# Start-up of the kernel: splitting of the first two weight units, scaling of the first input tile, and an early activation-table touch

A Trainium2 kernel in raw Bass, reviewed for correctness before it was run.

## The reference

~~~python
import math
import jax, jax.numpy as jnp
from jax import lax
import numpy as np
D_MODEL = 1024
BATCH = 1
SEQ = 512
DEPTH = 1
NSA_HEADS = 16
NSA_KV_GROUPS = 4
NSA_Q_PER_GROUP = NSA_HEADS // NSA_KV_GROUPS
NSA_HEAD_DIM = 64
CMP_BLOCK = 32
CMP_STRIDE = 16
CMP_HIDDEN = 4 * NSA_HEAD_DIM
SEL_BLOCK = 64
SEL_TOPK = 8
WINDOW = 512
Q_BLOCK = 64
SSM_D_INNER = 2 * D_MODEL
SSM_HEAD_DIM = 64
SSM_HEADS = SSM_D_INNER // SSM_HEAD_DIM
SSM_GROUPS = 4
SSM_STATE = 128
SSM_CONV = 4
SSM_CHUNK = 128
FFN_HIDDEN = 2816
FFN_CONV = 3
Q_W = NSA_HEADS * NSA_HEAD_DIM
KV_W = NSA_KV_GROUPS * NSA_HEAD_DIM
NSA_GATE_W = 3 * NSA_HEADS
SSM_BC_W = SSM_GROUPS * SSM_STATE
SSM_XBC_W = SSM_D_INNER + 2 * SSM_BC_W
IN_SIZES = (Q_W, KV_W, KV_W, KV_W, KV_W, KV_W, KV_W, NSA_GATE_W, SSM_D_INNER, SSM_XBC_W, SSM_HEADS, D_MODEL, D_MODEL)
IN_W = Q_W + 6 * KV_W + NSA_GATE_W + SSM_D_INNER + SSM_XBC_W + SSM_HEADS + 2 * D_MODEL
EPS = 1e-6
NEG_INF = -1e30
kernel_name = 'hybrid_nsa_ssd_convglu_block'
def rms_norm(x, w):
    xf = x.astype(jnp.float32)
    y = xf * lax.rsqrt(jnp.mean(xf * xf, axis=-1, keepdims=True) + EPS)
    return (y * w.astype(jnp.float32)).astype(x.dtype)
def causal_depthwise_conv(x, w, b):
    width = w.shape[0]
    y = lax.conv_general_dilated(x, w[:, None, :].astype(x.dtype), window_strides=(1,),
                                 padding=[(width - 1, 0)], dimension_numbers=('NWC', 'WIO', 'NWC'),
                                 feature_group_count=x.shape[-1])
    return y + b.astype(x.dtype)
def split_columns(u, sizes):
    return jnp.split(u, np.cumsum(sizes)[:-1].tolist(), axis=-1)
def alibi_slopes():
    h = jnp.arange(1, NSA_HEADS + 1, dtype=jnp.float32)
    return jnp.exp2(-8.0 * h / NSA_HEADS).reshape(NSA_KV_GROUPS, NSA_Q_PER_GROUP)
def masked_softmax(s, mask):
    return jax.nn.softmax(jnp.where(mask, s, NEG_INF), axis=-1)
def compress_blocks(kv, tok_idx, pe, w1, w2):
    blk = kv[:, tok_idx] + pe[None, None, :, None, :].astype(kv.dtype)
    b, nc = blk.shape[:2]
    flat = jnp.transpose(blk, (0, 1, 3, 2, 4)).reshape(b, nc, NSA_KV_GROUPS, CMP_BLOCK * NSA_HEAD_DIM)
    return jax.nn.silu(flat @ w1) @ w2
def nsa_mixer(q, k_cmp, v_cmp, k_sel, v_sel, k_win, v_win, g_branch,
              q_gain, k_gain, pe_k, pe_v, wk1, wk2, wv1, wv2):
    b, s = q.shape[:2]
    G, R, dh = NSA_KV_GROUPS, NSA_Q_PER_GROUP, NSA_HEAD_DIM
    f32 = jnp.float32
    q = rms_norm(q.reshape(b, s, G, R, dh), q_gain) * (dh ** -0.5)
    q = jnp.transpose(q, (0, 2, 3, 1, 4))
    def kv_heads(u):
        return u.reshape(b, s, G, dh)
    nc = (s - CMP_BLOCK) // CMP_STRIDE + 1
    cmp_start = jnp.arange(nc) * CMP_STRIDE
    tok_idx = cmp_start[:, None] + jnp.arange(CMP_BLOCK)[None, :]
    cmp_end = cmp_start + CMP_BLOCK - 1
    kc = rms_norm(compress_blocks(kv_heads(k_cmp), tok_idx, pe_k, wk1, wk2), k_gain[0]).transpose(0, 2, 1, 3)
    vc = compress_blocks(kv_heads(v_cmp), tok_idx, pe_v, wv1, wv2).transpose(0, 2, 1, 3)
    nb = s // SEL_BLOCK
    n_sel = min(SEL_TOPK, nb)
    ks = rms_norm(kv_heads(k_sel), k_gain[1]).transpose(0, 2, 1, 3).reshape(b, G, nb, SEL_BLOCK, dh)
    vs = kv_heads(v_sel).transpose(0, 2, 1, 3).reshape(b, G, nb, SEL_BLOCK, dh)
    blk_start = jnp.arange(nb) * SEL_BLOCK
    overlap = ((cmp_start[:, None] <= blk_start[None, :] + SEL_BLOCK - 1)
               & (cmp_end[:, None] >= blk_start[None, :])).astype(f32)
    pad = ((0, 0), (0, 0), (WINDOW, 0), (0, 0))
    kw = jnp.pad(rms_norm(kv_heads(k_win), k_gain[2]).transpose(0, 2, 1, 3), pad)
    vw = jnp.pad(kv_heads(v_win).transpose(0, 2, 1, 3), pad)
    slopes = alibi_slopes()[None, :, :, None, None]
    nqb = s // Q_BLOCK
    q_blocks = jnp.moveaxis(q.reshape(b, G, R, nqb, Q_BLOCK, dh), 3, 0)
    gates = jax.nn.sigmoid(g_branch.astype(f32)).reshape(b, nqb, Q_BLOCK, G, R, 3)
    g_blocks = jnp.transpose(gates, (1, 0, 3, 4, 2, 5))
    bi = jnp.arange(b)[:, None, None, None]
    gi = jnp.arange(G)[None, :, None, None]
    def attend_block(args):
        qb, gb, i = args
        start = i * Q_BLOCK
        t = start + jnp.arange(Q_BLOCK)
        s_c = jnp.einsum('bgrqd,bgcd->bgrqc', qb, kc).astype(f32)
        d_c = t[:, None] - cmp_end[None, :]
        vis_c = d_c >= 0
        p_c = masked_softmax(s_c - slopes * d_c, vis_c) * jnp.any(vis_c, axis=-1, keepdims=True)
        o_c = jnp.einsum('bgrqc,bgcd->bgrqd', p_c.astype(vc.dtype), vc)
        imp = jnp.einsum('bgrqc,cj->bgqj', p_c, overlap)
        cur = t // SEL_BLOCK
        j = jnp.arange(nb)[None, :]
        forced = (j == 0) | (j == cur[:, None]) | (j == cur[:, None] - 1)
        causal_blk = j * SEL_BLOCK <= t[:, None]
        score = jnp.where(forced, jnp.inf, jnp.where(causal_blk, imp, -jnp.inf))
        _, idx = lax.top_k(score, n_sel)
        k_g = ks[bi, gi, idx].reshape(b, G, Q_BLOCK, n_sel * SEL_BLOCK, dh)
        v_g = vs[bi, gi, idx].reshape(b, G, Q_BLOCK, n_sel * SEL_BLOCK, dh)
        pos = (idx[..., None] * SEL_BLOCK + jnp.arange(SEL_BLOCK)).reshape(b, G, Q_BLOCK, n_sel * SEL_BLOCK)
        d_s = (t[:, None] - pos)[:, :, None]
        s_s = jnp.einsum('bgrqd,bgqkd->bgrqk', qb, k_g).astype(f32)
        p_s = masked_softmax(s_s - slopes * d_s, d_s >= 0)
        o_s = jnp.einsum('bgrqk,bgqkd->bgrqd', p_s.astype(v_g.dtype), v_g)
        k_w = lax.dynamic_slice_in_dim(kw, start, Q_BLOCK + WINDOW, axis=2)
        v_w = lax.dynamic_slice_in_dim(vw, start, Q_BLOCK + WINDOW, axis=2)
        pos_w = start - WINDOW + jnp.arange(Q_BLOCK + WINDOW)
        d_w = t[:, None] - pos_w[None, :]
        vis_w = (d_w >= 0) & (d_w < WINDOW) & (pos_w[None, :] >= 0)
        s_w = jnp.einsum('bgrqd,bgkd->bgrqk', qb, k_w).astype(f32)
        p_w = masked_softmax(s_w - slopes * d_w, vis_w)
        o_w = jnp.einsum('bgrqk,bgkd->bgrqd', p_w.astype(v_w.dtype), v_w)
        return gb[..., 0:1] * o_c + gb[..., 1:2] * o_s + gb[..., 2:3] * o_w
    o = lax.map(attend_block, (q_blocks, g_blocks, jnp.arange(nqb)))
    return jnp.transpose(o, (1, 0, 4, 2, 3, 5)).reshape(b, s, NSA_HEADS * dh).astype(v_cmp.dtype)
def segsum(a):
    n = a.shape[-1]
    a_rep = jnp.broadcast_to(a[..., :, None], a.shape + (n,))
    a_rep = jnp.where(jnp.tril(jnp.ones((n, n), bool), -1), a_rep, 0.0)
    seg = jnp.cumsum(a_rep, axis=-2)
    return jnp.where(jnp.tril(jnp.ones((n, n), bool), 0), seg, -jnp.inf)
def ssd_chunked(x, dt, a, bm, cm):
    b, s = x.shape[:2]
    nc, L, G, E = s // SSM_CHUNK, SSM_CHUNK, SSM_GROUPS, SSM_HEADS // SSM_GROUPS
    f32 = jnp.float32
    x = x.reshape(b, nc, L, G, E, SSM_HEAD_DIM).astype(f32)
    dt = dt.reshape(b, nc, L, G, E)
    xdt = x * dt[..., None]
    a_dt = jnp.transpose(dt * a.reshape(G, E), (0, 3, 4, 1, 2))
    bm = bm.reshape(b, nc, L, G, SSM_STATE).astype(f32)
    cm = cm.reshape(b, nc, L, G, SSM_STATE).astype(f32)
    a_cum = jnp.cumsum(a_dt, axis=-1)
    decay_mat = jnp.exp(segsum(a_dt))
    cb = jnp.einsum('bclgn,bcsgn->bgcls', cm, bm)
    y_diag = jnp.einsum('bgecls,bcsgep->bclgep', cb[:, :, None] * decay_mat, xdt)
    decay_states = jnp.exp(a_cum[..., -1:] - a_cum)
    states = jnp.einsum('bclgn,bgecl,bclgep->bcgepn', bm, decay_states, xdt)
    chunk_decay = jnp.exp(a_cum[..., -1])
    def step(h, inp):
        st, dec = inp
        return dec[..., None, None] * h + st, h
    h0 = jnp.zeros((b, G, E, SSM_HEAD_DIM, SSM_STATE), f32)
    _, prev = lax.scan(step, h0, (jnp.moveaxis(states, 1, 0), jnp.moveaxis(chunk_decay, 3, 0)))
    prev = jnp.moveaxis(prev, 0, 1)
    y_off = jnp.einsum('bclgn,bcgepn,bgecl->bclgep', cm, prev, jnp.exp(a_cum))
    return (y_diag + y_off).reshape(b, s, SSM_HEADS, SSM_HEAD_DIM)
def ssd_mixer(z, xbc, dt_raw, conv_w, conv_b, dt_bias, a_log, d_skip, norm_w):
    b, s = z.shape[:2]
    f32 = jnp.float32
    xbc = jax.nn.silu(causal_depthwise_conv(xbc, conv_w, conv_b))
    xs, bm, cm = split_columns(xbc, (SSM_D_INNER, SSM_BC_W, SSM_BC_W))
    xs = xs.reshape(b, s, SSM_HEADS, SSM_HEAD_DIM)
    bm = bm.reshape(b, s, SSM_GROUPS, SSM_STATE)
    cm = cm.reshape(b, s, SSM_GROUPS, SSM_STATE)
    dt = jax.nn.softplus(dt_raw.astype(f32) + dt_bias.astype(f32))
    a = -jnp.exp(a_log.astype(f32))
    y = ssd_chunked(xs, dt, a, bm, cm) + d_skip.astype(f32)[:, None] * xs.astype(f32)
    y = y.reshape(b, s, SSM_D_INNER) * jax.nn.silu(z.astype(f32))
    yg = y.reshape(b, s, SSM_GROUPS, SSM_D_INNER // SSM_GROUPS)
    yg = yg * lax.rsqrt(jnp.mean(yg * yg, axis=-1, keepdims=True) + EPS)
    return (yg.reshape(b, s, SSM_D_INNER) * norm_w.astype(f32)).astype(z.dtype)
def conv_glu_ffn(h, w_up, conv_w, conv_b, w_down):
    u = causal_depthwise_conv(h @ w_up, conv_w, conv_b)
    gate, val = jnp.split(u, 2, axis=-1)
    return (jax.nn.silu(gate) * val) @ w_down
def setup_inputs(seed: int = 0) -> dict:
    key = jax.random.key(seed)
    k = jax.random.split(key, 32)
    f32 = jnp.float32
    L = DEPTH
    dh = NSA_HEAD_DIM
    def nrm(kk, shape, scale):
        return jax.random.normal(kk, shape, f32) * scale
    dt0 = jnp.exp(jax.random.uniform(k[14], (L, SSM_HEADS), f32, math.log(1e-3), math.log(1e-1)))
    return {
        'x': nrm(k[0], (BATCH, SEQ, D_MODEL), 1.0),
        'norm1_w': 1.0 + nrm(k[1], (L, D_MODEL), 0.02),
        'w_in': nrm(k[2], (L, D_MODEL, IN_W), D_MODEL ** -0.5),
        'nsa_q_gain': 1.0 + nrm(k[3], (L, dh), 0.02),
        'nsa_k_gain': 1.0 + nrm(k[4], (L, 3, dh), 0.02),
        'cmp_pe_k': nrm(k[5], (L, CMP_BLOCK, dh), 0.02),
        'cmp_pe_v': nrm(k[6], (L, CMP_BLOCK, dh), 0.02),
        'cmp_wk1': nrm(k[7], (L, CMP_BLOCK * dh, CMP_HIDDEN), (CMP_BLOCK * dh) ** -0.5),
        'cmp_wk2': nrm(k[8], (L, CMP_HIDDEN, dh), CMP_HIDDEN ** -0.5),
        'cmp_wv1': nrm(k[9], (L, CMP_BLOCK * dh, CMP_HIDDEN), (CMP_BLOCK * dh) ** -0.5),
        'cmp_wv2': nrm(k[10], (L, CMP_HIDDEN, dh), CMP_HIDDEN ** -0.5),
        'ssm_conv_w': nrm(k[11], (L, SSM_CONV, SSM_XBC_W), SSM_CONV ** -0.5),
        'ssm_conv_b': nrm(k[12], (L, SSM_XBC_W), 0.01),
        'ssm_dt_bias': dt0 + jnp.log(-jnp.expm1(-dt0)),
        'ssm_a_log': jnp.log(jax.random.uniform(k[13], (L, SSM_HEADS), f32, 1.0, 16.0)),
        'ssm_d': 1.0 + nrm(k[15], (L, SSM_HEADS), 0.01),
        'ssm_norm_w': 1.0 + nrm(k[16], (L, SSM_D_INNER), 0.02),
        'w_proj_a': nrm(k[17], (L, Q_W, D_MODEL), Q_W ** -0.5),
        'w_proj_b': nrm(k[18], (L, SSM_D_INNER, D_MODEL), SSM_D_INNER ** -0.5),
        'w_out': nrm(k[19], (L, D_MODEL, D_MODEL), D_MODEL ** -0.5),
        'norm2_w': 1.0 + nrm(k[20], (L, D_MODEL), 0.02),
        'ffn_w_up': nrm(k[21], (L, D_MODEL, 2 * FFN_HIDDEN), D_MODEL ** -0.5),
        'ffn_conv_w': nrm(k[22], (L, FFN_CONV, 2 * FFN_HIDDEN), FFN_CONV ** -0.5),
        'ffn_conv_b': nrm(k[23], (L, 2 * FFN_HIDDEN), 0.01),
        'ffn_w_down': nrm(k[24], (L, FFN_HIDDEN, D_MODEL), FFN_HIDDEN ** -0.5),
    }
def reference(x, norm1_w, w_in, nsa_q_gain, nsa_k_gain, cmp_pe_k, cmp_pe_v, cmp_wk1, cmp_wk2,
              cmp_wv1, cmp_wv2, ssm_conv_w, ssm_conv_b, ssm_dt_bias, ssm_a_log, ssm_d, ssm_norm_w,
              w_proj_a, w_proj_b, w_out, norm2_w, ffn_w_up, ffn_conv_w, ffn_conv_b, ffn_w_down):
    for layer in range(DEPTH):
        h = rms_norm(x, norm1_w[layer])
        (q, k_c, v_c, k_s, v_s, k_w, v_w, g_nsa, z, xbc, dt_raw,
         gate_a, gate_b) = split_columns(h @ w_in[layer], IN_SIZES)
        y_a = nsa_mixer(q, k_c, v_c, k_s, v_s, k_w, v_w, g_nsa, nsa_q_gain[layer], nsa_k_gain[layer],
                        cmp_pe_k[layer], cmp_pe_v[layer], cmp_wk1[layer], cmp_wk2[layer],
                        cmp_wv1[layer], cmp_wv2[layer])
        y_b = ssd_mixer(z, xbc, dt_raw, ssm_conv_w[layer], ssm_conv_b[layer], ssm_dt_bias[layer],
                        ssm_a_log[layer], ssm_d[layer], ssm_norm_w[layer])
        merged = jax.nn.sigmoid(gate_a) * (y_a @ w_proj_a[layer]) + jax.nn.sigmoid(gate_b) * (y_b @ w_proj_b[layer])
        x = x + merged @ w_out[layer]
        x = x + conv_glu_ffn(rms_norm(x, norm2_w[layer]), ffn_w_up[layer], ffn_conv_w[layer],
                             ffn_conv_b[layer], ffn_w_down[layer])
    return x
_drawn_inputs = setup_inputs
def setup_inputs(seed=0):
    import zlib
    import numpy as np
    out = dict(_drawn_inputs(seed))
    spreads = {}
    factors = {'norm1_w': 3.089,
     'nsa_q_gain': 8.0,
     'nsa_k_gain': 8.0,
     'cmp_pe_k': 8.0,
     'cmp_pe_v': 31.114,
     'ssm_conv_b': 7.769,
     'ssm_d': 64.0,
     'ssm_norm_w': 5.524,
     'norm2_w': 4.363,
     'ffn_conv_b': 8.0}
    for name, (base, spread) in spreads.items():
        noise = np.random.default_rng([zlib.crc32(name.encode()), seed]).standard_normal(out[name].shape)
        drawn = base * np.exp(spread * noise) if base else spread * noise
        out[name] = __import__('jax').numpy.asarray(drawn.astype(out[name].dtype))
    for name, factor in factors.items():
        out[name] = (out[name] * factor).astype(out[name].dtype)
    return out
~~~

## The kernel before

This version passed the check below.

Parts that the change does not touch are left out, as marked.

~~~python
from contextlib import ExitStack
import concourse.bass as bass
from concourse import mybir
F32 = mybir.dt.float32
F32R = mybir.dt.float32r
I32 = mybir.dt.int32
ALU = mybir.AluOpType
ACT = mybir.ActivationFunctionType
AX = mybir.AxisListType
ds = bass.ds
P = 128
T = 512
NT = T // P
D = 1024
KD = D // P
G = 4
R = 4
DH = 64
NH = G * R
NC = (T - 32) // 16 + 1
NW = 32 * G - 1
SH = 32
SE = SH // G
SD = 2048
F = 2816
FB = F // P
SLOTS = 4
EPS = 1e-6
NEG = -1e30
C_Q, C_KC, C_VC, C_KS, C_VS, C_KW, C_VW = 0, 1024, 1280, 1536, 1792, 2048, 2304
C_GATE, C_Z, C_X = 2560, 2608, 4656
C_B, C_C = C_X + SD, C_X + SD + 512
C_DT, C_GA, C_GB = 7728, 7760, 8784
CW, CB_, QG, KG = 0, 96, 120, 121
FW01, PEK, PEV = 0, 88, 104
FW2, FBI, N1, N2, SN = 0, 44, 88, 96, 104
PRE_BLOCKS = 13
GROUP_BLOCKS = 14
GATE_BLOCKS = 2 * KD
EARLY_GATES = 8
U_GRP = B_GRP = PRE_BLOCKS
U_GAT = B_GAT = PRE_BLOCKS + G * GROUP_BLOCKS
U_MRG = B_MRG = U_GAT + GATE_BLOCKS - EARLY_GATES
U_OUT, B_OUT = U_MRG + 3 * KD, B_MRG + 2 * KD
U_UP, B_UP = U_OUT + KD, B_OUT
U_DN, B_DN = U_UP + 2 * FB, B_UP + 2 * FB
UNITS = U_DN + FB
OB, OC, OQ, OZ, OX = 0, 1, 2, 6, 10
X0_UNITS = (7, 10, 11, 12)
PAIRS = {5, 8} | {U_GRP + GROUP_BLOCKS * g + o for g in range(G) for o in ((OQ, OQ + 2, OZ, OZ + 2) if g < G - 1 else (OZ, OZ + 2))}
# ... lines 51 to 65 left out
def program(nc, io, out, spill):
    with ExitStack() as ctx:
        def sb(name, shape, dt=F32, c=ctx):
            return c.enter_context(nc.sbuf_tensor(name, shape, dt))
        def bank(name):
            return ctx.enter_context(nc.psum_tensor(name, [P, 512], F32))
        def sem(name):
            return ctx.enter_context(nc.semaphore(name))
# ... lines 74 to 149 left out
        WID = 1280
# ... lines 151 to 159 left out
        piece_b = sb("piece_b", [P, 2 * WID], c=ph1)
        pT = [sb(f"pT_{n}", [P, WID], F32R, ph1) for n in ("hi", "lo")]
        pcT = [sb(f"pcT_{n}", [P, T], F32R, ph1) for n in ("heads01", "heads23")]
        xd = [sq[:, c, :, :].rearrange("p i n -> p (i n)") for c in range(2)] + [xcx[:, 2, :], xcx[:, 3, :]]
# ... lines 164 to 183 left out
        sg = sb("sg", [P, GATE_BLOCKS - EARLY_GATES, T], c=ph2)
        yT = [sb("yT_hi", [P, 24, T], F32R, ph2), sb("yT_lo", [P, 24, T], F32R, ph2)]
        mT = hT
        pj = sb("pj", [P, 2, T], c=ph2)
        ph2.close()
        ph12.close()
        ph3 = ExitStack()
        h2T = [sb("h2T_hi", [P, KD, T], F32R, ph3), sb("h2T_lo", [P, KD, T], F32R, ph3)]
        x1 = sb("x1", [P, NT, D], c=ph3)
        xres = sb("xres", [P, NT, D], c=ph3)
        otile = [sb(f"otile{i}", [P, D // 2], c=ph3) for i in range(NT)]
        u_rw = sb("u_raw", [P, 2 * T], c=ph3)
        u_raw = [u_rw[:, T * i:T * (i + 1)] for i in range(2)]
        u_c = [sb(f"u_c{i}", [P, T], c=ph3) for i in range(2)]
        u_a = sb("u_a", [P, T], c=ph3)
        rcol = sb("rcol", [P, NT, P], c=ph3)
        rrow = sb("rrow", [P, T], c=ph3)
        aT = [sb("aT_hi", [P, FB, T], F32R, ph3), sb("aT_lo", [P, FB, T], F32R, ph3)]
        ph3.close()
        gb = [bank("g0"), bank("g1")]
        tb = [bank("t0"), bank("t1")]
        s0, s1, s2, ob = bank("s0"), bank("s1"), bank("s2"), bank("ob")
        w_loaded = [sem("w_loaded0"), sem("w_loaded1")]
        w_hi, w_lo, mm_done, g_rel = sem("w_hi"), sem("w_lo"), sem("mm_done"), sem("g_rel")
        x_loaded = [sem(f"x_loaded{i}") for i in range(NT)]
        n_loaded, pc_fill, pc_copied = sem("n_loaded"), sem("pc_fill"), sem("pc_copied")
        p_loaded, c_loaded, cst_ready, pe_added = (sem(n) for n in ("p_loaded", "c_loaded", "cst_ready", "pe_added"))
        const_ready, prow_zero = sem("const_ready"), sem("prow_zero")
        t_fill, t_rel = sem("t_fill"), sem("t_rel")
        act_seq, dve_seq, pool_seq = sem("act_seq"), sem("dve_seq"), sem("pool_seq")
        x_rstd, sumsq, xT_fill, h_hi, h_lo = (sem(n) for n in ("x_rstd", "sumsq", "xT_fill", "h_hi", "h_lo"))
        xn_ready = [sem(f"xn_ready{i}") for i in range(NT)]
        sp_in, sp_exp, sp_u, sp_ln, ea_log, adt_ready = (sem(n) for n in (
            "sp_in", "sp_exp", "sp_u", "sp_ln", "ea_log", "adt_ready"))
        hid_ready, kc_ready, gates_ready = (sem(n) for n in ("hid_ready", "kc_ready", "gates_ready"))
        r_hi, r_lo, kcs_hi = sem("r_hi"), sem("r_lo"), sem("kcs_hi")
        tokn_ready, gcopy_ready, vcg_ready = sem("tokn_ready"), sem("gcopy_ready"), sem("vcg_ready")
        v_hi, v_lo, pT_hi, pcT_hi = (sem(n) for n in ("v_hi", "v_lo", "pT_hi_done", "pcT_hi_done"))
        o_half, o_fold, hb_ready, cb_ready = sem("o_half"), sem("o_fold"), sem("hb_ready"), sem("cb_ready")
        c_fill, c_rel, tap_done, xd_ready = sem("c_fill"), sem("c_rel"), sem("tap_done"), sem("xd_ready")
        s_fill, s_rel, c_sub, c_exp, pc_ready = (sem(n) for n in (
            "s_fill", "s_rel", "c_sub", "c_exp", "pc_ready"))
        p_exp, p_ready, pv_done = sem("p_exp"), sem("p_ready"), sem("pv_done")
        y_ready, z_ready = sem("y_ready"), sem("z_ready")
        o_stored, z_stored = [sem("o_stored0"), sem("o_stored1")], sem("z_stored")
        conv_done, xc_ready = sem("conv_done"), sem("xc_ready")
        am_ready, seg_fill, seg_exp, m_ready, ymm = (sem(n) for n in (
            "am_ready", "seg_fill", "seg_exp", "m_ready", "ymm"))
        am_lo, adt_split, qk_rooted, pcT_lo = sem("am_lo"), sem("adt_split"), sem("qk_rooted"), sem("pcT_lo")
        xdt_made, sq_summed = sem("xdt_made"), sem("sq_summed")
        xdt_ready, state_ready, yz_ready, ysq_done, yn_rstd, yn_ready = (sem(n) for n in (
            "xdt_ready", "state_ready", "yz_ready", "ysq_done", "yn_rstd", "yn_ready"))
        bar = [sem("phase1_over"), sem("phase2_over")]
        y_loaded = [sem(f"y_loaded{i}") for i in range(6)]
        yT_hi, yT_lo, xr_loaded = sem("yT_hi_done"), sem("yT_lo_done"), sem("xr_loaded")
# ... lines 239 to 245 left out
        TP, TG = 7, 55
        SG = 8 * 3 + 1
        K_BACK, K_CS, K_Y, K_CMP, K_XZ, K_BT, K_ST, K_YO = 0, 4, 5, 17, 43, 47, 49, 52
        K_UNIT = [9, 13, 19, 23, 27, 31, 35, 39]
# ... lines 250 to 253 left out
        HEADS = ((0, QG), (2, KG + 1), (3, KG + 2), (1, QG))
        CONVS = (0, 1, 2, 3, 4, 5)
# ... lines 256 to 298 left out
        def _(sp):
            def load(u, parts):
                if u >= 2:
                    sp.wait_ge(w_lo, u - 1)
                for dst, src in parts:
                    sp.dma_start(dst, src).then_inc(w_loaded[u % 2], 16)
            def halves(u, w):
                v, dst = w.rearrange("(k p) n -> p k n", p=P), wraw[u % 2]
# ... lines 307 to 312 left out
            for i in range(NT):
                sp.dma_start(xt[:, i, :], x_v[:, i, :]).then_inc(x_loaded[i], 16)
            sides(0, w_in_cols(C_GATE, 48), 48, w_in_cols(C_DT, 80), 80)
            halves(1, w_in_cols(C_KC))
            sp.wait_ge(prow_zero, 1)
            for slot in range(2):
                for r0, src, n in rows_of(slot):
# ... lines 320 to 389 left out
            def wide_load(u, w, kq, h):
                v = w[2 * P * kq:2 * P * (kq + 1), D // 2 * h:D // 2 * (h + 1)].rearrange("(k p) n -> p k n", p=P)
                load(u, [(wide(wraw[u % 2])[:, kk, :], v[:, kk, :]) for kk in range(2)])
            def out_unit(q):
                wide_load(U_OUT + q, io["w_out"][0], q % 4, q // 4)
# ... lines 395 to 425 left out
                sp.wait_ge(out_done[i], 48 if i == NT - 1 else 32)
        CONSTS = 7
        @block.gpsimd
        def _(pool):
            seq = Count(pool, pool_seq)
            for tile in (ident[:, :],):
                seq.done(nc.gpsimd.memset(tile, 0.0))
            for tile in (tri_le[:, :], gt[:, :], anyvis[:, :]):
                seq.done(nc.gpsimd.memset(tile, 1.0))
            seq.done(nc.gpsimd.iota(negdist[:, :], [[1, T]], base=P - T, channel_multiplier=-1,
                                    allow_small_or_imprecise_dtypes=True))
            seq.done(nc.gpsimd.iota(negdist_c[:, :, :], [[-P, NT], [16, NC]], base=31, channel_multiplier=-1,
                                    allow_small_or_imprecise_dtypes=True))
            seq.fence()
            nc.gpsimd.affine_select(out=ident[:, :], in_=ident[:, :], compare_op=ALU.not_equal, fill=1.0, base=0,
                                    pattern=[[-1, P]], channel_multiplier=1).then_inc(const_ready, 1)
            nc.gpsimd.affine_select(out=tri_le[:, :], in_=tri_le[:, :], compare_op=ALU.is_ge, fill=0.0, base=0,
                                    pattern=[[1, P]], channel_multiplier=-1).then_inc(const_ready, 1)
            nc.gpsimd.affine_select(out=gt[:, :], in_=gt[:, :], compare_op=ALU.is_gt, fill=0.0, base=0,
                                    pattern=[[-1, P]], channel_multiplier=1).then_inc(const_ready, 1)
            nc.gpsimd.memset(ones[:, :], 1.0).then_inc(const_ready, 1)
            nc.gpsimd.affine_select(out=negdist[:, :], in_=negdist[:, :], compare_op=ALU.is_ge, fill=NEG, base=T - P,
                                    pattern=[[-1, T]], channel_multiplier=1).then_inc(const_ready, 1)
            nc.gpsimd.affine_select(out=negdist_c[:, :, :], in_=negdist_c[:, :, :], compare_op=ALU.is_ge, fill=NEG,
                                    base=-31, pattern=[[P, NT], [-16, NC]], channel_multiplier=1).then_inc(const_ready, 1)
            nc.gpsimd.affine_select(out=anyvis[:, :], in_=anyvis[:, :], compare_op=ALU.is_ge, fill=0.0,
                                    base=-31, pattern=[[P, NT]], channel_multiplier=1).then_inc(const_ready, 1)
            pool.wait_ge(w_hi, 2)
            pool.wait_ge(w_lo, 1)
            nc.gpsimd.tensor_tensor(wlo[1][:, :, :], wraw[1][:, :, :], whi[1][:, :, :].bitcast(F32),
                                    ALU.subtract).then_inc(w_lo, 1)
            pool.wait_ge(adt_split, 1)
            pool.wait_ge(const_ready, CONSTS)
            pool.wait_ge(c_loaded, 80)
            for g in range(G):
                def skip(c):
                    pool.wait_ge(xdt_made, g * 4 + (c + 1))
                    nc.gpsimd.tensor_tensor(xd[c].rearrange("p (e d) -> p e d", e=SE), xd[c].rearrange(
                        "p (e d) -> p e d", e=SE), drow[:, 2, g * SE:(g + 1) * SE].unsqueeze(2).broadcast_to(
                            (P, SE, DH)), ALU.mult).then_inc(xd_ready, 1)
                for k in range(8):
                    if g or k >= 2:
                        pool.wait_ge(seg_fill, g * 8 + (k - 1))
                    if k == 0:
                        pool.wait_ge(c_rel, g + 1)
                    if k >= 2 and k % 2 == 0:
                        skip(k // 2 - 1)
                    nc.gpsimd.tensor_tensor(amask_hi[k % 2][:, :, :], tri_le[:, :].unsqueeze(1).broadcast_to((P, 4, P)),
                                            adtr[:, 0, k // 2, g * SE + 4 * (k % 2):g * SE + 4 * (k % 2) + 4].bitcast(
                                                F32).unsqueeze(2).broadcast_to((P, 4, P)), ALU.mult).then_inc(am_ready, 1)
                skip(3)
                if g < G - 1:
                    pool.wait_ge(qk_rooted, g + 2)
                    pool.wait_ge(state_ready, g * 3 + 3)
                    q_norm(nc.gpsimd, 0, 0)
                    k_norm(nc.gpsimd, 1, 2)
                    pool.wait_ge(t_fill, tau_of(g, K_YO + 1) + 1)
                    k_norm(nc.gpsimd, 2, 3)
                    q_norm(nc.gpsimd, 3, 1)
        @block.tensor
        def _(pe):
# ... lines 487 to 495 left out
            def ktile(par, slot, kk, movs, k, last):
                hi, lo = movs[0][:, k, :], movs[1][:, k, :]
                w, wl = whi[slot][:, kk, :], wlo[slot][:, kk, :]
                nc.tensor.matmul(gb[par][:, :], w, hi, start=k == 0, stop=False)
                nc.tensor.matmul(gb[par][:, :], w, lo, start=False, stop=False)
                return nc.tensor.matmul(gb[par][:, :], wl, hi, start=False, stop=last)
            def gemm(B, par, units, movs, between=None, rows_ready=(0, 0)):
                pe.wait_ge(g_rel, B - 1) if (not isinstance(B, int) or B >= 2) else None
                total = sum(n for _, n in units)
                k = 0
                for q, (u, n) in enumerate(units):
                    pe.wait_ge(w_lo, u + 1)
                    if rows_ready[q]:
                        pe.wait_ge(yT_lo, rows_ready[q])
# ... lines 510 to 515 left out
            def backs(e, g):
# ... lines 517 to 519 left out
                transposes(tau, par, [(tb[par][:, P * i:P * (i + 1)], tokn[e][:, i, :]) for i in range(NT)])
            def half_pair(u, h, between=None):
                pe.wait_ge(g_rel, u - 1)
                first = u - h
                pe.wait_ge(w_lo, first + 2)
                sl = slot_of(first)
                for t in range(2):
# ... lines 527 to 536 left out
            def start():
# ... lines 538 to 547 left out
                for i in (0, 1, 3, 2):
                    pe.wait_ge(xn_ready[i], 1)
                    for k in range(KD - 1):
                        columns(k, (i,))
                pe.wait_ge(w_lo, 1)
                for k in range(KD):
                    pe.wait_ge(h_lo, k + 1)
# ... lines 555 to 562 left out
                gemm(1, 1, [(1, 8)], hT)
            def block_of(u, between=None):
                gemm(u, u % 2, [(u, 8)], hT, between)
            pe.wait_ge(const_ready, CONSTS)
            for _ in range(32):
                nc.tensor.transpose(gb[0][:, 0:P], ident[:, :], ident[:, :])
# ... lines 569 to 797 left out
            def wide_unit(u, rows, k0, banks, first, last, acc):
                pe.wait_ge(w_lo, u + 1)
                w, wl = wide(whi[slot_of(u)]), wide(wlo[slot_of(u)])
                for i in range(NT):
                    for kk in range(2):
                        hi, lo = (t[:, k0 + kk, P * i:P * (i + 1)] for t in rows)
                        start, stop = first and kk == 0, last and kk == 1
                        nc.tensor.matmul(banks[i][:, :], hi, w[:, kk, :], start=start, stop=False)
                        nc.tensor.matmul(banks[i][:, :], hi, wl[:, kk, :], start=False, stop=False)
                        ins = nc.tensor.matmul(banks[i][:, :], lo, w[:, kk, :], start=False, stop=stop)
                    if last and i < NT - 1:
# ... lines 809 to 831 left out
            pe.wait_ge(x1_ready, NT + 1)
            pe.wait_ge(w_lo, U_UP + 1)
            for k in range(KD):
                if k == 3:
# ... lines 836 to 846 left out
                    ins = nc.tensor.matmul(tb[0][:, P * i:P * (i + 1)], rcol[:, i, :], ident[:, :], start=True, stop=True)
                ins.then_inc(rrow_fill, 1)
            gemm(B_UP + 1, (B_UP + 1) % 2, [(U_UP + 1, 8)], h2T, {5: rstd_row})
            for j in range(1, FB):
                for q in range(2):
                    gemm(j * 2 + (B_UP + q), (B_UP + q) % 2, [(j * 2 + (U_UP + q), 8)], h2T)
            for q in range(FB):
                h, kq = q // (FB // 2), q % (FB // 2)
                if h == 0:
                    pe.wait_ge(a_lo, 2 * kq + 2)
                if q == FB // 2:
                    pe.wait_ge(g_rel, B_DN)
                wide_unit(U_DN + q, aT, 2 * kq, tok_banks[h], kq == 0, kq == FB // 2 - 1, o_acc)
        @block.scalar
        def _(act):
            seq = Count(act, act_seq)
            def hi(u):
                if done_for_slot(u):
                    act.wait_ge(mm_done, done_for_slot(u))
                act.wait_ge(w_loaded[u % 2], 32 * (u // 2 + 1))
                nc.scalar.activation(whi[slot_of(u)][:, :, :], wraw[u % 2][:, :, :], ACT.Copy).then_inc(w_hi, 1)
            def t_wait(tau):
                act.wait_ge(t_fill, tau + 1)
            def h_high(k):
                act.wait_ge(xT_fill, k + 1)
                nc.scalar.activation(hT[0][:, k, :], xT_banks[k][:, :], ACT.Copy,
                                     scale=pcol[:, 2, N1 + k:N1 + k + 1]).then_inc(h_hi, 1)
            act.wait_ge(prow_zero, 1)
            for r0, src, n in rows_of(2):
                act.dma_start(prow[r0:r0 + n, 2, :], src).then_inc(n_loaded, 16)
            for i in range(NT):
                act.wait_ge(x_loaded[i], 16)
                if i:
                    act.wait_ge(sumsq, i)
                nc.scalar.activation(sqj[:, :], xt[:, i, :], ACT.Square, accum_out=stat[:, i:i + 1]).then_inc(sumsq, 1)
            def x_scale(i):
                act.wait_ge(x_rstd, 1 + i // 2)
                nc.scalar.activation(xt[:, i, :], xt[:, i, :], ACT.Copy, scale=rstd[:, i:i + 1]).then_inc(xn_ready[i], 1)
            x_scale(1)
            t_wait(0)
            nc.scalar.activation(pcol[:, 2, :], tb[0][:, 0:P], ACT.Copy).then_inc(t_rel, 1)
            hi(0)
            x_scale(2)
            hi(1)
            act.wait_ge(t_rel, 1)
            for k in range(KD):
                h_high(k)
            act.wait_ge(pc_fill, 1)
            nc.scalar.activation(pcol[:, 0:2, :], s0[:, 0:256].rearrange("p (q n) -> p q n", q=2), ACT.Copy).then_inc(pc_copied, 1)
            act.wait_ge(pc_copied, 1)
            act.wait_ge(p_loaded, 16 * 11)
            nc.scalar.activation(spt[5][:, 0, :], drow[:, 1, :], ACT.Exp).then_inc(ea_log, 1)
            hi(2)
            act.wait_ge(mm_done, 1)
            nc.scalar.activation(small[:, :], gb[0][:, :], ACT.Copy).then_inc(g_rel, 1)
            hi(3)
            def stack_tokens(b):
                act.wait_ge(mm_done, b + 1)
                q, blk = (b - 1) // 2, (b - 1) % 2
                src = gb[b % 2]
                for half in range(2):
                    rows_ = src[DH * half:DH * (half + 1), :]
                    gg = 2 * blk + half
                    nc.scalar.activation(cst[q][0:DH, gg, :], rows_[:, 0:T:2], ACT.Copy).then_inc(cst_ready, 1)
                    ins_ = nc.scalar.activation(cst[q][DH:P, gg, :], rows_[:, 1:T:2], ACT.Copy)
                    if half == 0:
                        ins_.then_inc(cst_ready, 1)
                ins_.then_inc(g_rel, 1)
            def evac_x(g, q, following=True):
                u = x_unit(g, q)
                act.wait_ge(mm_done, u + 1)
# ... lines 918 to 920 left out
                if following:
                    hi(u + 3)
            def first_tap(g, q):
                col = conv_col(g, q)
# ... lines 925 to 927 left out
            def evac_tokens(u, h, keys):
# ... lines 929 to 932 left out
                if keys:
                    ins_ = nc.scalar.activation(sq_k[:, :, 2 * h:2 * h + 2, :], src[:, :, :, 0:DH], ACT.Square)
                else:
                    ins_ = nc.scalar.activation(sq[:, :, 2 * h:2 * h + 2, :], src, ACT.Square)
                ins_.then_inc(g_rel, 1)
                hi(u + 3)
            stack_tokens(1)
            hi(4)
            t_wait(1)
            seq.done(nc.scalar.activation(gates[:, :, :], tb[1][:, :].rearrange("p (i n) -> p i n", i=NT)[:, :, 0:48],
# ... lines 943 to 945 left out
            for b in range(2, 5):
                stack_tokens(b)
                hi(b + 3)
            act.wait_ge(sp_in, 1)
            nc.scalar.activation(spt[1][:, :, :], spt[1][:, :, :], ACT.Exp).then_inc(sp_exp, 1)
# ... lines 951 to 986 left out
            def y_square(g, c):
                act.wait_ge(yz_ready, g * 4 + (c + 1))
                if c:
                    act.wait_ge(ysq_done, g * 4 + c)
                nc.scalar.activation(junk[:, :], zs[:, c, :], ACT.Square, accum_out=stat[:, c:c + 1]).then_inc(ysq_done, 1)
            def y_scale(g):
                act.wait_ge(yn_rstd, g + 1)
                for c in range(2):
                    nc.scalar.activation(zs[:, c, :], zs[:, c, :], ACT.Copy, scale=rstd[:, c:c + 1]).then_inc(yn_ready, 1)
            def y_back_out(g):
                act.wait_ge(t_rel, tau_of(g + 1, K_Y))
# ... lines 998 to 1010 left out
            for g in range(G):
# ... lines 1012 to 1070 left out
                def out_half(r):
# ... lines 1072 to 1075 left out
                    nc.scalar.activation(obuf[r // 2][to:to + DH, :], ob[fr:fr + DH, :], ACT.Copy).then_inc(o_half, 1)
                def o_out(pair):
                    act.wait_ge(o_fold, g * R + (2 * pair + 2))
                    spill_to(g * 2 + pair, obuf[pair][:, :], o_stored[pair])
                def exps(n, tiles=(3, 2, 1, 0)):
# ... lines 1081 to 1268 left out
            for k in range(4, KD):
                h2_high(k)
            hi(U_UP + 2)
            hi(U_UP + 3)
            act.wait_ge(rrow_fill, 1)
            nc.scalar.activation(rrow[:, :], tb[0][:, :], ACT.Copy).then_inc(rrow_ready, 1)
# ... lines 1275 to 1281 left out
            for j in range(1, FB):
                hi(j * 2 + (U_UP + 2))
                silu_gate(j - 1)
                a_round(j - 1)
                hi(j * 2 + (U_UP + 3))
            silu_gate(FB - 1)
            a_round(FB - 1)
            for q in range(FB - 2):
                hi(U_DN + q + 2)
        @block.vector
        def _(dve):
            seq = Count(dve, dve_seq)
            V = nc.vector
            def rsqrt(dst, src, n, scale, last=None):
                rows_ = src.shape[0]
                v, y, a = (newton[i][0:rows_, 0:n] for i in range(3))
                seq.done(V.tensor_scalar(v, src, scale, EPS, ALU.mult, ALU.add))
                seq.fence()
                seq.done(V.tensor_scalar(a.bitcast(I32), v.bitcast(I32), 1, None, ALU.logical_shift_right))
                seq.fence()
                seq.done(V.tensor_scalar(y.bitcast(I32), a.bitcast(I32), -1, 0x5F3759DF, ALU.mult, ALU.add))
                for it in range(3):
                    seq.fence()
                    seq.done(V.scalar_tensor_tensor(a, y, -0.5, y, ALU.mult, ALU.mult))
                    seq.fence()
                    seq.done(V.tensor_tensor(a, a, v, ALU.mult))
                    seq.fence()
                    out_ = dst if it == 2 else y
                    ins_ = V.scalar_tensor_tensor(out_, a, 1.5, y, ALU.add, ALU.mult)
                    if it == 2 and last is not None:
                        ins_.then_inc(last, 1)
                    else:
                        seq.done(ins_)
                if last is None:
                    seq.fence()
            def lo(u):
                dve.wait_ge(w_hi, u + 1)
                V.tensor_tensor(wlo[slot_of(u)][:, :, :], wraw[u % 2][:, :, :], whi[slot_of(u)][:, :, :].bitcast(F32),
                                ALU.subtract).then_inc(w_lo, 1)
            def h_rest(k):
                dve.wait_ge(h_hi, k + 1)
                V.scalar_tensor_tensor(hT[1][:, k, :], xT_banks[k][:, :], pcol[:, 2, N1 + k:N1 + k + 1],
                                       hT[0][:, k, :].bitcast(F32), ALU.mult, ALU.subtract).then_inc(h_lo, 1)
            V.memset(prow[:, :, :], 0.0).then_inc(prow_zero, 1)
            seq.done(V.memset(kcT[:, :, :], 0.0))
            for h in range(NH):
                seq.done(V.memset(slopes[:, h:h + 1], 2.0 ** (-8.0 * (h + 1) / NH)))
            for pair in range(2):
                cols = slice(2 * pair, 2 * pair + 2)
                dve.wait_ge(sumsq, 2 * pair + 2)
                rsqrt(rstd[:, cols], stat[:, cols], 2, 1.0 / D, last=x_rstd)
                dve.wait_ge(x_rstd, pair + 1)
                i = 3 * pair
                V.tensor_scalar(xt[:, i, :], xt[:, i, :], rstd[:, i:i + 1], None, ALU.mult).then_inc(xn_ready[i], 1)
            lo(0)
            dve.wait_ge(t_rel, 1)
            for k in range(KD):
                h_rest(k)
            dve.wait_ge(w_lo, 2)
            lo(2)
            dve.wait_ge(pc_copied, 1)
            seq.done(V.tensor_scalar(pcol[:, 0, QG:QG + 1], pcol[:, 0, QG:QG + 1], DH ** -0.5, None, ALU.mult))
            seq.done(V.memset(ss[:, :, :], 1.0))
            raw, e, u, lnu, w, al = spt
            def step_sizes():
                dve.wait_ge(t_rel, 2)
                dve.wait_ge(ea_log, 1)
                seq.done(V.tensor_tensor(raw[:, :, :], raw[:, :, :],
                                         drow[:, 0, :].unsqueeze(1).broadcast_to((P, NT, SH)), ALU.add))
                seq.fence()
                V.scalar_tensor_tensor(e[:, :, :], raw[:, :, :], -1.0, raw[:, :, :], ALU.mult, ALU.min).then_inc(sp_in, 1)
            def conv(g, q):
                col = conv_col(g, q)
                w = [pcol[:, 0, col + 24 * s + CW:col + 24 * s + CW + 1] for s in range(3)]
                x_, y_ = raw_tile(q), conv_tile(q)
                dve.wait_ge(tap_done, 6 * g + q + 1)
                for s in range(1, 4):
                    if s > 1:
                        seq.fence()
                    ins_ = V.scalar_tensor_tensor(y_[:, s:T], x_[:, 0:T - s], w[3 - s], y_[:, s:T], ALU.mult, ALU.add)
                    if s < 3:
                        seq.done(ins_)
# ... lines 1364 to 1390 left out
            dve.wait_ge(sp_exp, 1)
            V.tensor_scalar(u[:, :, :], e[:, :, :], 1.0, None, ALU.add).then_inc(sp_u, 1)
            lo(7)
            dve.wait_ge(sp_u, 1)
            seq.done(V.scalar_tensor_tensor(w[:, :, :], u[:, :, :], -1.0, e[:, :, :], ALU.add, ALU.subtract))
            seq.done(V.reciprocal(dt_all[:, :, :], u[:, :, :]))
            seq.fence()
# ... lines 1398 to 1409 left out
            seq.done(V.tensor_copy(adtr[:, 0, :, :], adt[:, :, :]))
            dve.wait_ge(const_ready, CONSTS)
            seq.done(V.tensor_copy(gtr[:, :], gt[:, :]))
            seq.fence()
            V.tensor_tensor(adtr[:, 1, :, :], adt[:, :, :], adtr[:, 0, :, :].bitcast(F32), ALU.subtract).then_inc(adt_split, 1)
            dve.wait_ge(adt_split, 1)
            dve.wait_ge(t_rel, 5)
# ... lines 1417 to 1443 left out
            dve.wait_ge(t_fill, TP)
            dve.wait_ge(const_ready, CONSTS)
            dve.wait_ge(c_loaded, 80)
            seq.done(V.memset(cs[:, :, :, :], 0.0))
# ... lines 1448 to 1466 left out
            def y_root(gy):
# ... lines 1468 to 1470 left out
                for c in (2, 3):
                    V.tensor_scalar(zs[:, c, :], zs[:, c, :], rstd[:, c:c + 1], None, ALU.mult).then_inc(yn_ready, 1)
            def value_low(g, br):
                dve.wait_ge(v_hi, g * 2 + (br + 1))
                V.tensor_tensor(vst[:, br, :, 1, :], tokq[:, 2 + br, :, DH:P], vst[:, br, :, 0, :].bitcast(F32),
                                ALU.subtract).then_inc(v_lo, 1)
            for g in range(G):
                u0 = U_GRP + GROUP_BLOCKS * g
# ... lines 1479 to 1484 left out
                def q_lo(e, r, g=g):
                    dve.wait_ge(r_hi, g * 6 + (2 if e == 0 else 6))
                    bank_ = tb[tau_of(g, K_BACK + e) % 2]
                    for rows, other in ((slice(0, DH), slice(DH, P)), (slice(DH, P), slice(0, DH))):
                        t_ = qs[r + rows.start // DH]
                        V.scalar_tensor_tensor(t_[other, :], bank_[rows, :], pcol[rows, 0, QG:QG + 1],
                                               t_[rows, :].bitcast(F32), ALU.mult, ALU.subtract).then_inc(r_lo, 1)
                    dve.wait_ge(r_lo, g * 6 + (4 if e == 0 else 8))
                    dve.sem_inc(t_rel, 1)
                def k_lo(e, g=g):
                    dve.wait_ge(r_hi, g * 6 + (e + 2))
                    gain = HEADS[e][1]
                    V.scalar_tensor_tensor(kll[e - 1][:, :], tb[tau_of(g, K_BACK + e) % 2][:, :], pcol[:, 0, gain:gain + 1],
                                           khh[e - 1][:, :].bitcast(F32), ALU.mult, ALU.subtract).then_inc(r_lo, 1)
                    dve.wait_ge(r_lo, g * 6 + (e + 4))
                    dve.sem_inc(t_rel, 1)
# ... lines 1501 to 1534 left out
                def comp_exponents():
# ... lines 1536 to 1539 left out
                    V.tensor_tensor(cs3, cs3, cstat[:, 0, :].unsqueeze(2).broadcast_to((P, NT * R, NC)),
                                    ALU.subtract).then_inc(c_sub, 1)
                def comp_probs():
                    dve.wait_ge(c_exp, g + 1)
# ... lines 1544 to 1569 left out
                def p_low(n, js=range(NT)):
                    if n == 0 and g:
                        rel(K_UNIT[0] - 1)
                    for j in js:
                        dve.wait_ge(pT_hi, g * 32 + (4 * n + j + 1))
                        w = P * (NT - j)
                        V.tensor_tensor(pT[1][:, offT[j]:offT[j] + w], tb[T_(K_UNIT[n] + j) % 2][:, 0:w],
                                        pT[0][:, offT[j]:offT[j] + w].bitcast(F32), ALU.subtract).then_inc(t_rel, 1)
                def cmp_low():
                    for q in range(2):
                        dve.wait_ge(pcT_hi, g * 4 + (2 * q + 2))
                        cols = slice(256 * q, 256 * (q + 1))
                        for half in range(2):
                            rows, other = (slice(DH * h, DH * (h + 1)) for h in (half, 1 - half))
                            V.tensor_tensor(pcT[half][other, cols], tb[T_(K_CMP + q) % 2][rows, 0:256],
                                            pcT[half][rows, cols].bitcast(F32), ALU.subtract).then_inc(pcT_lo, 1)
                        dve.wait_ge(pcT_lo, g * 4 + (2 * q + 2))
                        dve.sem_inc(t_rel, 1)
# ... lines 1588 to 1664 left out
                for k in range(6):
# ... lines 1666 to 1668 left out
                    if k < 3:
                        rel(K_ST + k)
                        if k == 0:
                            V.tensor_copy(rstd[:, 0:1], state[:, 0, 0:1]).then_inc(state_ready, 1)
                        else:
                            seq.done(V.tensor_tensor(heads(state[:, k, :]), heads(state[:, k - 1, :]),
# ... lines 1675 to 1700 left out
            for s in range(EARLY_GATES + 2, GATE_BLOCKS):
                lo(U_GAT - EARLY_GATES + s + 2)
                if s > EARLY_GATES + 2:
# ... lines 1704 to 1706 left out
                    V.tensor_tensor(part, part.bitcast(F32), yT[0][:, 4 * i:4 * i + 4, :].bitcast(F32),
                                    ALU.subtract).then_inc(yT_lo, 1)
            dve.wait_ge(yT_hi, 6)
            part = yT[1][:, 20:24, :]
            V.tensor_tensor(part, part.bitcast(F32), yT[0][:, 20:24, :].bitcast(F32), ALU.subtract).then_inc(yT_lo, 1)
            dve.wait_ge(gates_ready, 2)
            for m2 in range(KD // 2):
                if m2 == 2:
                    dve.wait_ge(gates_ready, 3)
                for j in range(2):
# ... lines 1717 to 1728 left out
                    dve.wait_ge(m_hi, m + 1)
                    V.tensor_tensor(one(mT[1], m), hstage[j][:, :], one(mT[0], m).bitcast(F32), ALU.subtract).then_inc(m_lo, 1)
                    lo(U_MRG + 3 * m + 4)
            dve.drain().then_inc(bar[1], 1)
            dve.wait_ge(bar[1], 2)
            dve.wait_ge(mm_done, U_OUT)
            def h2_rest(k):
                dve.wait_ge(h2_hi, k + 1)
                V.scalar_tensor_tensor(h2T[1][:, k, :], x1T_banks[k % 4][:, :], pcol[:, 2, N2 + k:N2 + k + 1],
                                       h2T[0][:, k, :].bitcast(F32), ALU.mult, ALU.subtract).then_inc(h2_lo, 1)
            for q in range(2, 6):
                lo(U_OUT + q)
# ... lines 1741 to 1764 left out
            rsqrt(rstd[:, 0:NT], stat[:, :], NT, 1.0 / D)
            V.tensor_copy(rcol[:, :, :], rstd[:, 0:NT].unsqueeze(2).broadcast_to((P, NT, P))).then_inc(x1_rstd, 1)
            lo(U_UP + 2)
            dve.wait_ge(rrow_ready, 1)
# ... lines 1769 to 1790 left out
            def a_rest(j):
                dve.wait_ge(a_hi, j + 1)
                sl = (lambda t: t[:, j, :]) if isinstance(j, int) else (
                    lambda t: t[:, ds(j, 1), :].rearrange("p a t -> p (a t)"))
                V.tensor_tensor(sl(aT[1]), u_a[:, :], sl(aT[0]).bitcast(F32), ALU.subtract).then_inc(a_lo, 1)
                dve.wait_ge(a_lo, j + 1)
            u_taps(0, 0)
# ... lines 1798 to 1822 left out
_INS = ['x', 'norm1_w', 'w_in', 'nsa_q_gain', 'nsa_k_gain', 'cmp_pe_k', 'cmp_pe_v', 'cmp_wk1', 'cmp_wk2', 'cmp_wv1',
        'cmp_wv2', 'ssm_conv_w', 'ssm_conv_b', 'ssm_dt_bias', 'ssm_a_log', 'ssm_d', 'ssm_norm_w', 'w_proj_a',
        'w_proj_b', 'w_out', 'norm2_w', 'ffn_w_up', 'ffn_conv_w', 'ffn_conv_b', 'ffn_w_down']
def kernel(**inputs):
# ... lines 1827 to 1831 left out
    for name in _INS:
        a = np.ascontiguousarray(inputs[name])
        arrays[f"in_{name}"] = a
        io[name] = nc.dram_tensor(f"in_{name}", a.shape, mybir.dt.from_np(a.dtype), kind="ExternalInput").ap()
    out = nc.dram_tensor("out", (1, T, D), F32, kind="ExternalOutput").ap()
    spill = nc.dram_tensor("spill", (24, P, T), F32, kind="Internal").ap()
# ... lines 1838 to 1841 left out
~~~

## The change

The change shortens the start of the kernel by relieving ScalarE and VectorE before the first matmuls. GpSimd now makes both the rounded high part and the remainder of weight units 0 and 1, straight after it has built the constants. ScalarE runs a one-column `Square` while the input is still loading, so the activation table is in place early, and it takes over the scaling of input tile 0. VectorE then computes both pairs of reciprocal roots back to back and scales only tile 3.

~~~diff
--- before.py
+++ after.py
@@ -207,9 +207,9 @@
         w_hi, w_lo, mm_done, g_rel = sem("w_hi"), sem("w_lo"), sem("mm_done"), sem("g_rel")
         x_loaded = [sem(f"x_loaded{i}") for i in range(NT)]
         n_loaded, pc_fill, pc_copied = sem("n_loaded"), sem("pc_fill"), sem("pc_copied")
         p_loaded, c_loaded, cst_ready, pe_added = (sem(n) for n in ("p_loaded", "c_loaded", "cst_ready", "pe_added"))
-        const_ready, prow_zero = sem("const_ready"), sem("prow_zero")
+        const_ready, prow_zero, table_cell = sem("const_ready"), sem("prow_zero"), sem("table_cell")
         t_fill, t_rel = sem("t_fill"), sem("t_rel")
         act_seq, dve_seq, pool_seq = sem("act_seq"), sem("dve_seq"), sem("pool_seq")
         x_rstd, sumsq, xT_fill, h_hi, h_lo = (sem(n) for n in ("x_rstd", "sumsq", "xT_fill", "h_hi", "h_lo"))
         xn_ready = [sem(f"xn_ready{i}") for i in range(NT)]
@@ -449,12 +449,14 @@
             nc.gpsimd.affine_select(out=negdist_c[:, :, :], in_=negdist_c[:, :, :], compare_op=ALU.is_ge, fill=NEG,
                                     base=-31, pattern=[[P, NT], [-16, NC]], channel_multiplier=1).then_inc(const_ready, 1)
             nc.gpsimd.affine_select(out=anyvis[:, :], in_=anyvis[:, :], compare_op=ALU.is_ge, fill=0.0,
                                     base=-31, pattern=[[P, NT]], channel_multiplier=1).then_inc(const_ready, 1)
-            pool.wait_ge(w_hi, 2)
-            pool.wait_ge(w_lo, 1)
-            nc.gpsimd.tensor_tensor(wlo[1][:, :, :], wraw[1][:, :, :], whi[1][:, :, :].bitcast(F32),
-                                    ALU.subtract).then_inc(w_lo, 1)
+            for u in range(2):
+                pool.wait_ge(w_loaded[u], 32)
+                nc.gpsimd.tensor_copy(whi[u][:, :, :], wraw[u][:, :, :]).then_inc(w_hi, 1)
+                pool.wait_ge(w_hi, u + 1)
+                nc.gpsimd.tensor_tensor(wlo[u][:, :, :], wraw[u][:, :, :], whi[u][:, :, :].bitcast(F32),
+                                        ALU.subtract).then_inc(w_lo, 1)
             pool.wait_ge(adt_split, 1)
             pool.wait_ge(const_ready, CONSTS)
             pool.wait_ge(c_loaded, 80)
             for g in range(G):
@@ -870,25 +872,28 @@
             def h_high(k):
                 act.wait_ge(xT_fill, k + 1)
                 nc.scalar.activation(hT[0][:, k, :], xT_banks[k][:, :], ACT.Copy,
                                      scale=pcol[:, 2, N1 + k:N1 + k + 1]).then_inc(h_hi, 1)
+            act.wait_ge(table_cell, 1)
+            seq.done(nc.scalar.activation(rstd[:, 0:1], stat[:, 0:1], ACT.Square))
             act.wait_ge(prow_zero, 1)
             for r0, src, n in rows_of(2):
                 act.dma_start(prow[r0:r0 + n, 2, :], src).then_inc(n_loaded, 16)
             for i in range(NT):
                 act.wait_ge(x_loaded[i], 16)
                 if i:
                     act.wait_ge(sumsq, i)
+                else:
+                    seq.fence()
                 nc.scalar.activation(sqj[:, :], xt[:, i, :], ACT.Square, accum_out=stat[:, i:i + 1]).then_inc(sumsq, 1)
             def x_scale(i):
                 act.wait_ge(x_rstd, 1 + i // 2)
                 nc.scalar.activation(xt[:, i, :], xt[:, i, :], ACT.Copy, scale=rstd[:, i:i + 1]).then_inc(xn_ready[i], 1)
+            x_scale(0)
             x_scale(1)
             t_wait(0)
             nc.scalar.activation(pcol[:, 2, :], tb[0][:, 0:P], ACT.Copy).then_inc(t_rel, 1)
-            hi(0)
             x_scale(2)
-            hi(1)
             act.wait_ge(t_rel, 1)
             for k in range(KD):
                 h_high(k)
             act.wait_ge(pc_fill, 1)
@@ -1321,20 +1326,19 @@
             def h_rest(k):
                 dve.wait_ge(h_hi, k + 1)
                 V.scalar_tensor_tensor(hT[1][:, k, :], xT_banks[k][:, :], pcol[:, 2, N1 + k:N1 + k + 1],
                                        hT[0][:, k, :].bitcast(F32), ALU.mult, ALU.subtract).then_inc(h_lo, 1)
+            V.memset(stat[:, 0:1], 0.0).then_inc(table_cell, 1)
             V.memset(prow[:, :, :], 0.0).then_inc(prow_zero, 1)
             seq.done(V.memset(kcT[:, :, :], 0.0))
             for h in range(NH):
                 seq.done(V.memset(slopes[:, h:h + 1], 2.0 ** (-8.0 * (h + 1) / NH)))
             for pair in range(2):
                 cols = slice(2 * pair, 2 * pair + 2)
                 dve.wait_ge(sumsq, 2 * pair + 2)
                 rsqrt(rstd[:, cols], stat[:, cols], 2, 1.0 / D, last=x_rstd)
-                dve.wait_ge(x_rstd, pair + 1)
-                i = 3 * pair
-                V.tensor_scalar(xt[:, i, :], xt[:, i, :], rstd[:, i:i + 1], None, ALU.mult).then_inc(xn_ready[i], 1)
-            lo(0)
+            dve.wait_ge(x_rstd, 2)
+            V.tensor_scalar(xt[:, 3, :], xt[:, 3, :], rstd[:, 3:4], None, ALU.mult).then_inc(xn_ready[3], 1)
             dve.wait_ge(t_rel, 1)
             for k in range(KD):
                 h_rest(k)
             dve.wait_ge(w_lo, 2)
~~~

## The check

The check is the build for the chip, then a run in the instruction-level simulator with its race detector on. The run must end, and the outputs must be finite and agree with the reference within bounds. The ways it can end:

A. it passes
B. a data race: two accesses to the same memory (SBUF, PSUM or DRAM) that nothing orders, a PSUM bank conflict among them
C. a semaphore race: a wait that different increments can meet, or an increment or clear that is not ordered with a wait and can change what the wait sees
D. deadlock or hang: instructions wait on each other for ever, whether the build finds the cycle, the simulator stops, or the run times out
E. NaN or inf turns up in an output or on the way
F. wrong values: finite, but they differ from the reference by more than the check allows
G. a read of memory that was never written or still holds another tile's data, or an access out of bounds
H. the build refuses the kernel: no space, an operand or instruction that the hardware rules do not allow, or a check of the builder such as low-precision accumulation
I. the chip stops the program with an error

## The review, before the run

**Table touch (safe).** VectorE's `V.memset(stat[:, 0:1], 0.0).then_inc(table_cell, 1)` precedes ScalarE's read, so nothing unwritten is read. The later accumulator write to the same `stat` column follows `seq.fence()`. The dummy write to `rstd[:, 0:1]` comes before the first `sumsq` increment, and VectorE waits for `sumsq` 2 before writing `rstd`.

**Input scaling (safe).** `x_scale(0)` waits for `x_rstd` 1. `xn_ready[0]` now has only ScalarE as writer, and `xn_ready[3]` only VectorE. VectorE scales tile 3 after `x_rstd` 2, and `sumsq` 4 covers the load and ScalarE's read of that tile.

**Newton scratch (looked doubtful, closed).** The wait on `x_rstd` between the two `rsqrt` calls is gone. The last operation of pair 0 reads `a` and `y`. Pair 1 first writes `v`, whose last reader was already fenced. It overwrites `a` only after a fence on that first operation. Completion on one engine is in order, and the kernel relies on that elsewhere: in `stack_tokens`, one `g_rel` increment on the last copy covers four reads.

**Weight buffers (safe as data).** The load of unit 2 into `wraw[0]` waits for `w_lo` 1, and unit 3 waits for `w_lo` 2. Both follow GpSimd's last read of the buffer. `w_loaded[u]` at 32 is the value `hi(0)` and `hi(1)` used. PE reads slot 0 after `w_lo` 1 and slot 1 after `w_lo` 2.

**`w_lo` counts (safe).** GpSimd makes 1 and 2. VectorE has `dve.wait_ge(w_lo, 2)` before `lo(2)`, so the hand-over between engines is ordered.

**`w_hi` counts (least trusted).** All increments used to come from ScalarE, in program order. Now GpSimd makes the first two and ScalarE starts at `hi(2)`. GpSimd also waits on the semaphore itself: `pool.wait_ge(w_hi, u + 1)`.

For u = 0, `hi(2)` cannot interfere. It needs `w_loaded[0]` at 64, so unit 2 must have loaded, which needs `w_lo` 1.

For u = 1 the wait is for 2. GpSimd's order is copy 0, `w_lo` 1, copy 1, wait for 2. Once `w_lo` is 1, SP may load unit 2 and ScalarE may run `hi(2)`. Nothing visible in that chain waits for copy 1. The value 2 can therefore come from copies 0 and 1, or from copy 0 and `hi(2)`. In the second case the subtract for unit 1 would read `whi[1]` before the copy has landed.

The other waits before `hi(2)` include `x_rstd`, `t_fill`, `t_rel`, `xT_fill`, `pc_fill`, `pc_copied` and `p_loaded`. They would help if one of them followed a wait for `w_lo` 2. PE takes that wait in `gemm(1, 1, [(1, 8)], hT)`. The fill of `s0` most likely sits in the omitted lines just before it, after only `pe.wait_ge(w_lo, 1)`. `p_loaded` appears to belong to parameter loads that SP issues early. VectorE's wait for `w_lo` 2 feeds `lo(2)`, which itself needs `hi(2)`. No `act.wait_ge(w_hi, 2)` mirrors the VectorE guard.

In likely timing copy 1 finishes well before unit 2 has even arrived. That would keep values right, but it orders nothing for a detector that works from dependencies. `lo(2)` is unambiguous at `w_hi` 3, since `hi(3)` needs `w_lo` 2.

**Deadlock.** GpSimd's new waits need only its constants, the loads and its own increments. ScalarE's first wait needs VectorE's first instruction. No cycle found.

**Build and numerics.** GpSimd already wrote `wlo[1]`, so a float32r output there is not new. A `tensor_copy` to float32r on GpSimd should round as the VectorE one for `adtr` does. If it did not, only units 0 and 1 would lose precision.

Chances: A 0.19, B 0.06, C 0.67, D 0.02, E 0.01, F 0.02, G 0.01, H 0.02, I 0.00.

Forecast: C

## The result

The version failed with a semaphore race.

~~~text
SemaphoreRace: Activation (I-8546) increments semaphore 102:w_hi from 2 to 3 and is not ordered after Pool (I-664)'s wait for it >= 2, which can be met by Pool (I-662) (incremented it to 2) and also by this update: on hardware the wait may pass after either.
~~~

## The repair

A later version passed the same check. Against the failing version:

~~~diff
--- before.py
+++ after.py
@@ -895,18 +895,19 @@
             x_scale(2)
             act.wait_ge(t_rel, 1)
             for k in range(KD):
                 h_high(k)
             act.wait_ge(pc_fill, 1)
             nc.scalar.activation(pcol[:, 0:2, :], s0[:, 0:256].rearrange("p (q n) -> p q n", q=2), ACT.Copy).then_inc(pc_copied, 1)
             act.wait_ge(pc_copied, 1)
             act.wait_ge(p_loaded, 16 * 11)
             nc.scalar.activation(spt[5][:, 0, :], drow[:, 1, :], ACT.Exp).then_inc(ea_log, 1)
+            act.wait_ge(w_lo, 2)
             hi(2)
             act.wait_ge(mm_done, 1)
             nc.scalar.activation(small[:, :], gb[0][:, :], ACT.Copy).then_inc(g_rel, 1)
             hi(3)
             def stack_tokens(b):
                 act.wait_ge(mm_done, b + 1)
                 q, blk = (b - 1) // 2, (b - 1) % 2
                 src = gb[b % 2]
                 for half in range(2):
~~~

## Why

**The fault.** Before the change, every printed increment of `w_hi` came from ScalarE, in program order: `hi(0)`, `hi(1)`, `hi(2)`. A value of 2 therefore always meant that units 0 and 1 had been rounded. Nothing had to order `hi(2)` after GpSimd's `pool.wait_ge(w_hi, 2)`, and that version passed.

The change gives `w_hi` two producers. GpSimd makes the first two increments with `nc.gpsimd.tensor_copy(whi[u][:, :, :], wraw[u][:, :, :]).then_inc(w_hi, 1)`. ScalarE's first increment is now `hi(2)`. GpSimd also consumes the semaphore, through `pool.wait_ge(w_hi, u + 1)`.

**How the message comes about.** In trip u = 0 the wait is for 1. `hi(2)` cannot meet it, because unit 2's load waits for `w_lo` 1, which only the subtract after that wait supplies.

In trip u = 1 the wait is for 2. Until that wait has passed, `w_lo` is at most 1, and this sequence is possible:

1. GpSimd's subtract for unit 0 raises `w_lo` to 1.
2. SP passes `sp.wait_ge(w_lo, u - 1)` for u = 2 and loads unit 2 into `wraw[0]`.
3. ScalarE sees `w_loaded[0]` at 64, runs `hi(2)` and increments `w_hi`.
4. Independently, GpSimd's copy for unit 1 increments `w_hi`.

Steps 3 and 4 have no order. The value 2 can come from the two copies, or from copy 0 and `hi(2)`.

The counts fit the message. Pool (I-662) took `w_hi` to 2, so it is the second increment, the copy in trip u = 1. The wait of Pool (I-664) is the wait for 2 in that trip. Activation (I-8546) took it from 2 to 3, so it is the third increment, `hi(2)`. The simulated run met them in the intended order; the detector objects that nothing enforces it.

**The repair.** It adds one line, `act.wait_ge(w_lo, 2)`, directly before `hi(2)`. The first two `w_lo` increments are GpSimd's two subtracts. VectorE's first comes from `lo(2)`, which follows `dve.wait_ge(w_lo, 2)` and also needs `hi(2)`. So `w_lo` 2 can only mean that the subtract for unit 1 has completed, and that subtract runs after the disputed wait. `hi(2)` is then ordered after the wait itself, and the value 2 has a single meaning.

This is a real ordering and does not merely silence the check. It closes no cycle: GpSimd's subtract for unit 1 needs the two loads, its constants and its own increments, nothing from `hi(2)`. The repaired version differs from the failing one by this line alone and passed. The table touch, `x_scale(0)`, the back-to-back `rsqrt` calls and the move of the rounding to GpSimd all stayed, so none of them had to be undone; the move of the rounding lacked only this order.

**Not settled.** An `act.wait_ge(w_hi, 2)` in the same place would order `hi(2)` after copy 1, but not after GpSimd's wait. Whether the detector would accept that is not run. How much start-up time the change saves, and how much of that the added wait costs, is not shown.

## On a chip

The wait can be met early on a chip: if copy 1 is late, `hi(2)` may already have brought `w_hi` to 2, and the subtract for unit 1 then starts without waiting for copy 1, so `wlo[1]` could be built from a stale `whi[1]`. The Trainium skill's GPSIMD page says that consecutive Pool instructions are not a barrier between cores; here each core would read only partitions it wrote itself, and nothing shown says whether those writes have landed, so wrong values are possible but not established. The rest follows from the code's waits.

## The review in hindsight

The review named the semaphore, the trip and both producers, and chose the right letter. The deciding step was to ask, for each wait on `w_hi`, which increments could supply its value. It cleared u = 0 through `w_lo` 1, then found for u = 1 that "The value 2 can therefore come from copies 0 and 1, or from copy 0 and `hi(2)`."

It also kept apart what the likely timing gives and what the code orders: copy 1 probably lands first, "but it orders nothing for a detector that works from dependencies." The tool's counts show copy 1 incrementing before `hi(2)` in the simulated run.

It went through most of the waits that stand before `hi(2)` and hedged where their producers lay in omitted lines. The result confirms that none of them supplied the order.

One imprecision concerns the missing guard. The review wrote that no `act.wait_ge(w_hi, 2)` mirrors the VectorE guard, but that guard is `dve.wait_ge(w_lo, 2)`. The `w_lo` form is the one that orders `hi(2)` after GpSimd's wait, and it is the one the repair uses.

## What to carry to other kernels

When part of a counted sequence moves to another engine, recheck every wait on that semaphore: a count that was unambiguous with one producer in program order may be met by a different set of increments with two. For each wait value, list the increments that could make it up, and require that the later producer's first increment is ordered after the earlier consumer's wait, or after every increment that the wait counts, as `lo(2)` is behind `dve.wait_ge(w_lo, 2)` here. Look for a wait on something that the consumer signals after its own wait, and check that no other increment can supply that value, as with `w_lo` 2 here; a load that usually takes longer gives no order.
